# A change to a kernel

A Trainium2 kernel in raw Bass. Each change is traced through the code before it is run; then its result is given, and at the end why.

## The inputs

From the reference program:

~~~python
D_MODEL = 1024
BATCH = 1
SEQ = 1024
DEPTH = 1
DEC_BATCH = 8
DEC_SEQ = 1
PAST_LEN = 2048
PAGE_SIZE = 128
H_A = 8
HD_A = 64
D_A = H_A * HD_A
D_LORA_W = 64
D_LORA_A = 64
D_LORA_G = 128
GN_EPS = 64e-5
H_Q = 8
H_KV = 2
G_Q = H_Q // H_KV
HD_B = 64
D_B = H_Q * HD_B
WINDOW = 128
ATTN_BLOCK = 128
N_KEYS = 128
N_EXPERTS = N_KEYS * N_KEYS
PEER_HEADS = 8
PEER_DKEY = 256
PEER_HALF = PEER_DKEY // 2
PEER_TOPK = 16
PEER_BLOCK = 128
OFF_R = 0
OFF_K = OFF_R + D_A
OFF_V = OFF_K + D_A
OFF_WD = OFF_V + D_A
OFF_AD = OFF_WD + D_LORA_W
OFF_GD = OFF_AD + D_LORA_A
SHIFT_W = OFF_GD + D_LORA_G
OFF_Q = SHIFT_W
OFF_KB = OFF_Q + D_B
OFF_VB = OFF_KB + H_KV * HD_B
OFF_GA = OFF_VB + H_KV * HD_B
OFF_GB = OFF_GA + D_MODEL
D_IN = OFF_GB + D_MODEL
N_MOD = 6
LN_EPS = 1e-5
DEEPNORM_ALPHA = (2.0 * DEPTH) ** 0.25
DEEPNORM_BETA = (8.0 * DEPTH) ** -0.25
NEG_INF = -1e30
kernel_name = 'rwkv7_swa_sink_peer_deepnorm_step'
~~~

The reference program's inputs, by name, type and shape:

~~~text
x_prompt: float32 [1, 1024, 1024]
x_sample: float32 [8, 1, 1024]
state_wkv: float32 [1, 8, 8, 64, 64]
state_shift: float32 [1, 8, 1792]
cache_k_win: float32 [1, 8, 128, 2, 64]
cache_v_win: float32 [1, 8, 128, 2, 64]
c_prompt: float32 [1, 1024]
c_sample: float32 [8, 1024]
ln_in_g: float32 [1024]
ln_in_b: float32 [1024]
w_ada: float32 [1, 1024, 6144]
b_ada: float32 [1, 6144]
w_in: float32 [1, 1024, 4608]
mu_shift: float32 [1, 1792]
rwkv_w0: float32 [1, 512]
rwkv_w2: float32 [1, 64, 512]
rwkv_a0: float32 [1, 512]
rwkv_a2: float32 [1, 64, 512]
rwkv_g2: float32 [1, 128, 512]
rwkv_k_k: float32 [1, 512]
rwkv_k_a: float32 [1, 512]
rwkv_r_k: float32 [1, 8, 64]
rwkv_gn_g: float32 [1, 512]
rwkv_gn_b: float32 [1, 512]
attn_sinks: float32 [1, 8]
w_pa: float32 [1, 512, 1024]
w_pb: float32 [1, 512, 1024]
w_o: float32 [1, 1024, 1024]
ln1_g: float32 [1, 1024]
ln1_b: float32 [1, 1024]
peer_wq: float32 [1, 1024, 2048]
peer_sub_keys: float32 [1, 2, 128, 128]
peer_u: float32 [1, 16384, 1024]
peer_v: float32 [1, 16384, 1024]
ln2_g: float32 [1, 1024]
ln2_b: float32 [1, 1024]
~~~

## The kernel

This version passes the check below. Parts that the changes do not touch are left out, as marked.

~~~python
from contextlib import ExitStack
import concourse.bass as bass
from concourse import mybir
F32 = mybir.dt.float32
F32R = mybir.dt.float32r
BF16 = mybir.dt.bfloat16
U32 = mybir.dt.uint32
ALU = mybir.AluOpType
ACT = mybir.ActivationFunctionType
AX_X = mybir.AxisListType.X
P = 128
D = 1024
KD = D // P
TP = 1024
NS = 8
T = TP + NS
NT = 3
TN = T // NT
HD = 64
NP = 4
NMOD = 48
# ... lines 22 to 24 left out
ALPHA = 2.0 ** 0.25
LN_EPS = 1e-5
GN_EPS = 64e-5
WIN = 128
NB = TP // WIN
NEG = -1e30
NH = 8
TOPK = 16
NKEY = 128
# ... lines 34 to 37 left out
    at = 0
# ... lines 39 to 47 left out
NVEC = _layout(VEC, [("ln_in_g", 8), ("ln_in_b", 8), ("ln_1_g", 8), ("ln_1_b", 8), ("ln_2_g", 8), ("ln_2_b", 8),
                     ("b_ada", NMOD), ("mu", 14), ("w0", 4), ("a0", 4), ("k_k", 4), ("k_a", 4), ("r_k", 4),
                     ("gn_g", 4), ("gn_b", 4)])
SH_M, SC_M, GT_M, SH_F, SC_F, GT_F = (8 * i for i in range(6))
# ... lines 52 to 66 left out
def kernel_program(nc, io):
    with ExitStack() as top:
        def sb(stack, name, shape, dt=F32):
            return stack.enter_context(nc.sbuf_tensor(name, shape, dt))
        def pb(stack, name, shape, dt=F32):
            return stack.enter_context(nc.psum_tensor(name, shape, dt))
        def sm(stack, *names):
            sems = [nc.alloc_semaphore(n) for n in names]
# ... lines 75 to 79 left out
        def sems(stack, *names):
            out = [nc.alloc_semaphore(n) for n in names]
            nc.all_engine_barrier()
            stack.callback(nc.clear_and_free_semaphores, out)
            return out
        consts = sb(top, "consts", [P, NCONST])
        vecs = sb(top, "vecs", [P, NVEC])
        mod = sb(top, "mod", [P, NMOD, 1 + NS])
        env = dict(nc=nc, io=io, sb=sb, pb=pb, sm=sm, sems=sems, consts=consts, vecs=vecs, mod=mod)
# ... lines 89 to 113 left out
        del env["x"], env["h"]
        with ExitStack() as pr:
            for n in ("dh", "dl"):
                env[n] = sb(pr, n, [P, KD, TDN], F32R)
            peer_queries(**env)
            env["sparse"] = Sparse(nc, io, sb, pb, sems, pr, consts)
# ... lines 120 to 128 stand in the diff
def vec(vecs, name, k=None):
    at, n = VEC[name]
    return vecs[:, at:at + n] if k is None else vecs[:, at + k:at + k + 1]
ADA = 256
ADA_FIRST = 8
ADA_REST = NMOD // 2 - ADA_FIRST
class Ada:
    def __init__(self, nc, sb, pb, sems, ph, consts, vecs, mod, c, slab, slots, first, count, tag):
        self.nc, self.consts, self.vecs, self.mod, self.c = nc, consts, vecs, mod, c
# ... lines 138 to 142 left out
        self.cleared, self.summed, self.row_ready, self.turned, self.biased = sems(
            ph, *(f"{n}_{tag}" for n in ("row_cleared", "slab_summed", "ada_row_ready", "ada_row_turned", "ada_biased")))
    def load(self, sp, io, n):
        if n >= self.slots:
            sp.wait_ge(self.summed, n - self.slots + 1)
        sp.dma_start(self.slab[:, n % self.slots], io["w_ada"][n + self.first]).then_inc(self.loaded[n % self.slots], 16)
# ... lines 149 to 163 left out
    def turn(self, pe, n):
# ... lines 165 to 169 left out
    def rows(self, act, n):
# ... lines 171 to 174 left out
    def bias(self, dve, scale_at):
        V = self.nc.vector
        at, size = 2 * self.first, 2 * self.count
# ... lines 178 to 185 left out
def modulation_and_input(nc, io, sb, pb, sm, sems, consts, vecs, mod, x, h, c, **_):
    with ExitStack() as ph:
# ... lines 188 to 192 left out
        x_loaded = (x0, x1, x2)
# ... lines 194 to 208 left out
                    sp.dma_start(io["x_saved"][:, :, t * TN:(t + 1) * TN], norm.tile(t)).then_inc(x_stored, 16)
# ... lines 210 to 234 left out
            def _(dve):
                ada.clear(dve)
                dve.wait_ge(sig_ready, 1)
                nc.vector.tensor_tensor(c[:], c[:], c_sig[:], ALU.mult).then_inc(silu_ready, 1)
                dve.wait_ge(small_loaded, 32)
                norm.centre(dve)
                link = Chain(dve, norm.chain)
                norm.scale_tile(dve, link, 0)
                norm.scale_tile(dve, link, 1)
                ada.bias(dve, SC_M)
                norm.scale_tile(dve, link, 2)
                dve.wait_ge(ada.biased, 2)
                norm.modulate_samples(dve, mod, h, SC_M, SH_M)
# ... lines 248 to 268 left out
class Norm:
    def __init__(self, nc, sb, pb, sm, ph, consts, vecs, x, name):
        self.nc, self.consts, self.vecs, self.x, self.name = nc, consts, vecs, x, name
        self.mean = sb(ph, f"mean_{name}", [P, NT, TN])
        self.rstd = sb(ph, f"rstd_{name}", [P, NT, TN])
        self.square = sb(ph, f"square_{name}", [P, NT, KD, TN])
# ... lines 275 to 282 left out
    def sums(self, out, src):
        for k in range(KD):
            mm = self.nc.tensor.matmul(out[:, 0:TN], col(self.consts, "mean"), src[:, k], start=k == 0, stop=k == KD - 1)
        return mm
    def sum_mean(self, pe, t):
        if t >= 2:
            pe.wait_ge(self.mean_ready, t)
        self.sums(self.mean_ps[t % 2], self.tile(t)).then_inc(self.mean_summed, 1)
# ... lines 291 to 301 left out
    def root(self, act, t):
        act.wait_ge(self.var_summed, t + 2)
        self.nc.scalar.activation(self.rstd[:, t], self.var_ps[t % 2][:, 0:TN], ACT.Sqrt,
                                  bias=col(self.consts, "ln_eps")).then_inc(self.std_ready, 1)
# ... lines 306 to 310 left out
    def scale_tile(self, dve, link, t):
        V = self.nc.vector
# ... lines 313 to 315 left out
        for k in range(KD):
            xk = self.tile(t)[:, k]
            V.tensor_scalar(xk, xk, vec(self.vecs, f"ln_{self.name}_g", k), vec(self.vecs, f"ln_{self.name}_b", k),
                            ALU.mult, ALU.add).then_inc(self.scaled, 1)
    def modulate_prompt(self, act, mod, h, sc, sh):
        for t in range(NT):
            tok = slice(t * TN, min((t + 1) * TN, TP))
            act.wait_ge(self.scaled, (t + 1) * KD + 1)
            for k in range(KD):
                self.nc.scalar.activation(h[:, k, tok], self.x[:, k, tok], ACT.Identity, scale=mod[:, sc + k, 0:1],
                                          bias=mod[:, sh + k, 0:1]).then_inc(self.modulated, 1)
    def modulate_samples(self, dve, mod, h, sc, sh):
        link = Chain(dve, self.modulated_samples)
        V = self.nc.vector
# ... lines 330 to 332 left out
def layernorm(nc, io, sb, pb, sm, consts, vecs, mod, x, name, h=None, modulate=None, out=None, **_):
    with ExitStack() as ph:
        norm = Norm(nc, sb, pb, sm, ph, consts, vecs, x, name)
        stored, = sm(ph, f"stored_{name}")
        with nc.Block() as block:
            @block.tensor
            def _(pe):
                for t in range(NT):
                    norm.sum_mean(pe, t)
                for t in range(NT):
                    norm.sum_square(pe, t)
            @block.scalar
            def _(act):
                for t in range(NT):
                    norm.copy(act, t)
                for t in range(NT):
                    norm.square_tile(act, t)
                for t in range(NT):
                    norm.root(act, t)
                if modulate:
                    norm.modulate_prompt(act, mod, h, *modulate)
            @block.vector
            def _(dve):
                norm.centre(dve)
                link = Chain(dve, norm.chain)
                for t in range(NT):
                    norm.scale_tile(dve, link, t)
                if modulate:
                    norm.modulate_samples(dve, mod, h, *modulate)
            @block.sync
            def _(sp):
                for t in range(NT):
                    tok = slice(t * TN, (t + 1) * TN)
                    sp.wait_ge(norm.scaled, (t + 1) * KD + 1)
                    sp.dma_start((io["x_saved"] if out is None else out)[:, :, tok], norm.tile(t)).then_inc(stored, 16)
                    if modulate:
                        sp.wait_ge(norm.modulated, (t + 1) * KD + 1)
                        if t == NT - 1:
                            sp.wait_ge(norm.modulated_samples, 3)
                        sp.dma_start(io["h_saved"][:, :, tok], h[:, :, tok]).then_inc(stored, 16)
                sp.wait_ge(stored, NT * (32 if modulate else 16) + 1)
def rwkv_inputs(nc, io, sb, pb, sems, consts, vecs, x, h, ya, ob, kt, kh, bh, vt, sgd, pc, ws, **_):
# ... lines 375 to 389 left out
    with ExitStack() as ph:
        w = sb(ph, "w", [P, 3, KD, P])
        w_small = sb(ph, "w_small", [P, NP, P])
        before = sb(ph, "before", [P, 14, NS])
# ... lines 394 to 410 left out
        with nc.Block() as block:
            @block.sync
            def _(sp):
                def load(n):
                    if n >= 3:
                        sp.wait_ge(projected, n - 2)
                    sp.dma_start(w[:, n % 3], io["w_in"][n]).then_inc(w_loaded[n % 3], 16)
# ... lines 418 to 506 left out
            def _(pool):
                for q in range(3):
                    for s in range(2):
                        nc.gpsimd.memset(raw[s][q][:, 0:1], 0.0).then_inc(edges_ready, 1)
# ... lines 511 to 570 left out
        self.nc, self.io, self.h, self.first = nc, io, h, first
# ... lines 572 to 574 left out
        self.loaded, self.summed, self.taken, self.stored = sm(
            ph, *(f"side_{n}_{tag}" for n in ("loaded", "summed", "taken", "stored")))
    def load(self, sp, n):
        sp.wait_ge(self.summed, n * NT + 1)
        sp.dma_start(self.w[:], self.io["w_side"][bass.ds(n + self.first, 1)].rearrange("o p k n -> p (o k) n"))\
            .then_inc(self.loaded, 16)
# ... lines 581 to 593 left out
        for at in products:
# ... lines 595 to 608 left out
def rwkv_scan(nc, io, sb, pb, sm, consts, x, h, ya, kt, kh, bh, vt, pc, **_):
    NL = len(LEVELS)
    with ExitStack() as ph:
        room = x[:].rearrange("p k n -> p (k n)")
        at = [0]
# ... lines 614 to 852 left out
            def _(sp):
                side.transfer(sp, NC)
                sp.wait_ge(state_ready, NC + 2)
                sp.dma_start(io["wkv_prompt_out"], state).then_inc(saved, 16)
                sp.wait_ge(saved, 17)
# ... lines 858 to 861 left out
        state, part, part2 = (room[:, q * n_state:(q + 1) * n_state].rearrange("p (a b c) -> p a b c", a=NP, b=NS)
                              for q in range(3))
        sum_ps = pb(ph, "sum_ps", [P, NP, NS, HD])
        spread_ps = pb(ph, "spread_ps", [P, NP, NS, HD])
        loaded, part_ready, summed, used, state_ready, chain, stored = sm(
            ph, "state_loaded", "part_ready", "part_summed", "sums_used", "new_state", "samples_chain", "new_state_stored")
# ... lines 868 to 872 left out
            def _(sp):
                sp.dma_start(state, io["state_wkv"]).then_inc(loaded, 16)
                sp.wait_ge(state_ready, 2)
                sp.dma_start(io["wkv_sample_out"], state).then_inc(stored, 16)
                sp.wait_ge(stored, 17)
            @block.tensor
            def _(pe):
                for n, (src, out) in enumerate(((part, sum_ps), (part2, spread_ps), (part, sum_ps))):
                    pe.wait_ge(part_ready, n + 2)
                    for p in range(NP):
                        mm = nc.tensor.matmul(out[:, p].rearrange("p a b -> p (a b)"), col(consts, "headsum"),
                                              src[:, p].rearrange("p a b -> p (a b)"), start=True, stop=True)
                    mm.then_inc(summed, 1)
# ... lines 886 to 906 left out
        square, rstd = ([sb(ph, f"gn_{what}{q}", [P, NT, TN]) for q in range(2)] for what in ("square", "rstd"))
# ... lines 908 to 918 left out
            def _(sp):
                sp.dma_start(g2[:], io["g2"]).then_inc(g2_loaded, 16)
                for n in range(ADA_REST):
                    ada.load(sp, io, n)
# ... lines 923 to 1005 left out
            bias = sb(ph, "bias", [P, 2, NH * 2 * WIN])
# ... lines 1007 to 1028 left out
                def _(sp):
                    sp.dma_start(qkv[:, NP:], io["side_saved"][:, NP:6]).then_inc(kv_loaded, 16)
                    sp.dma_start(qkv[:, 0:NP], io["side_saved"][:, 0:NP]).then_inc(q_loaded, 16)
                    sp.dma_start(bias[:], io["att_bias"]).then_inc(loaded, 16)
                    sp.dma_start(sinks[:], io["sinks"]).then_inc(loaded, 16)
                    sp.wait_ge(kv_loaded, 17)
                    sp.dma_start(io["k_win_prompt_out"], qkv[:, 4, TP - WIN:TP]).then_inc(kv_stored, 16)
                    sp.dma_start(io["v_win_prompt_out"], qkv[:, 5, TP - WIN:TP]).then_inc(kv_stored, 16)
                    side.transfer(sp, LEFT)
                    sp.wait_ge(kv_stored, 33)
# ... lines 1039 to 1069 left out
                            mm = nc.tensor.transpose(pt_ps[:, b, 0], vt[:, (4 * r + b) * P:(4 * r + b + 1) * P], col(consts, "ident"))
# ... lines 1071 to 1108 left out
                            mm = nc.tensor.transpose(ot_ps[:, c], o[:, c].rearrange("p a b -> p (a b)"), col(consts, "ident"))
# ... lines 1110 to 1222 left out
                    nc.tensor.transpose(v_ps[:], vt[:, TP:T], col(consts, "ident")).then_inc(pe_step, 1)
                    pe.wait_ge(dve_step, 5)
                    pe.wait_ge(act_step, 2)
                    nc.tensor.transpose(s_ps[:, 0:WIN], s_t[:].rearrange(flat), col(consts, "ident"))
# ... lines 1227 to 1229 left out
                    nc.tensor.transpose(pt_ps[:], s[:, 0:WIN], col(consts, "ident")[0:64, 0:64]).then_inc(pe_step, 1)
                    nc.tensor.transpose(row_ps[:], s[:, WIN:], col(consts, "ident")[0:64, 0:64]).then_inc(pe_step, 1)
# ... lines 1232 to 1287 left out
        gate = sb(ph, "gate", [P, 2, 2, T])
        part = sb(ph, "merge_part", [P, 2, 2, TN])
# ... lines 1290 to 1295 left out
        w_loaded, g_loaded = (w0_loaded, w1_loaded), (g0_loaded, g1_loaded)
# ... lines 1297 to 1299 left out
            def _(sp):
                with sp.Fori(0, KD // TURN) as i:
                    for m in range(TURN):
                        s = m % 2
                        sp.wait_ge(w_free, i * TURN + m + 2)
                        sp.dma_start(w[:, s].rearrange("p q k n -> p (q k n)"), io["w_merge"][bass.ds(i * TURN + m, 1)].rearrange("o p k n -> p (o k n)"))\
                            .then_inc(w_loaded[s], 16)
                        sp.dma_start(gate[:, s], io["side_saved"][:, bass.ds(i * (2 * TURN) + (2 * m + 6), 2), :])\
                            .then_inc(g_loaded[s], 16)
                sp.dma_start(x[:], io["x_saved"]).then_inc(x_back, 16)
                sp.wait_ge(x_back, 17)
# ... lines 1311 to 1325 left out
            def _(act):
                with act.Fori(0, KD // TURN) as i:
                    for m in range(TURN):
                        act.wait_ge(g_loaded[m % 2], i * (TURN * 8) + (m // 2 * 16 + 17))
                        nc.scalar.activation(gate[:, m % 2], gate[:, m % 2], ACT.Sigmoid).then_inc(gates_ready, 1)
                        for n in range(m * NT, (m + 1) * NT):
                            act.wait_ge(used, i * (TURN * NT) + (n + SETS + 2))
                            nc.scalar.activation(mh[:, bass.ds(i * TURN + m, 1), n % NT * TN:(n % NT + 1) * TN],
                                                 whole[:, n % 2].unsqueeze(1), ACT.Copy).then_inc(high, 1)
# ... lines 1335 to 1367 left out
        (u0, u1, self.high_ready, self.split, self.summed, self.ready, s0, s1) = sm(
            ph, *(f"{n}_{tag}" for n in ("w0_loaded", "w1_loaded", "w_high_ready", "w_split", "product_summed",
                                         "product_ready", "product0_stored", "product1_stored")))
        self.loaded, self.stored = (u0, u1), (s0, s1)
    def load(self, sp, n, slot):
        sp.wait_ge(self.split, n + 2)
        sp.dma_start(self.raw[:, slot], self.w[bass.ds(n + self.first, 1)].rearrange("o p k n -> p (o k) n"))\
            .then_inc(self.loaded[slot], 16)
# ... lines 1376 to 1408 left out
            def _(sp):
                for s in range(2):
                    mixed.load(sp, s, s)
                with sp.Fori(0, KD // 2 - 1) as i:
                    for s in range(2):
                        mixed.load(sp, i * 2 + (s + 2), s)
            @block.gpsimd
            def _(pool):
                pool.sem_inc(mixed.split, 2)
                with pool.Fori(0, KD // 2) as i:
                    for s in range(2):
                        mixed.split_low(pool, i * 2 + s, s)
            @block.tensor
            def _(pe):
                pe.sem_inc(mixed.summed, 2)
                with pe.Fori(0, KD // 2) as i:
                    for s in range(2):
                        for t in range(NT):
                            mixed.multiply(pe, i * 2 + s, s, t)
            @block.scalar
            def _(act):
                with act.Fori(0, KD // 2) as i:
                    for s in range(2):
                        mixed.split_high(act, i * 2 + s, s, i)
# ... lines 1433 to 1450 left out
TSP = 512
TDN = TP - TSP
TS = TSP + NS
SAMPLES = TSP // P
# ... lines 1455 to 1473 left out
        rows = sb(ph, "rows", [P, 2, KD, P])
# ... lines 1475 to 1482 left out
        HALF = KD // 2
        def members(i):
            return (i * P, P) if i < SAMPLES else (TSP, NS)
# ... lines 1486 to 1488 left out
                def load(n):
                    if n >= 2:
                        sp.wait_ge(w_low, n - 1)
                    sp.dma_start(raw[:, n % 2], io["peer_wq"][n]).then_inc(w_loaded[n % 2], 16)
# ... lines 1493 to 1539 left out
            def _(pool):
                for n in range(COUNT):
                    pool.wait_ge(w_high, n + 1)
                    if n >= 2:
                        pool.wait_ge(summed, n - 1)
                    nc.gpsimd.tensor_tensor(wl[:, n % 2], raw[:, n % 2], wh[:, n % 2].bitcast(F32), ALU.subtract)\
                        .then_inc(w_low, 1)
# ... lines 1547 to 1593 left out
RU, RV = 4, 8
GRP = 4
NSTEP = 4
U_SAMPLES = TSP
V_SAMPLES = TSP
class Sparse:
    def __init__(self, nc, io, sb, pb, sems, ph, consts):
        self.nc, self.io, self.consts = nc, io, consts
# ... lines 1602 to 1604 left out
        self.gate = sb(ph, "pick_gate", [P, SAMPLES, P])
# ... lines 1606 to 1615 left out
        self.ff = sb(ph, "ff_out", [P, 2, 512])
        self.ff_ps = pb(ph, "ff_ps", [P, 2, 512])
# ... lines 1618 to 1624 left out
        V = self.nc.vector
# ... lines 1626 to 1668 left out
        V = self.nc.vector
# ... lines 1670 to 1704 left out
        self.nc.tensor.transpose(ps, self.weight[:], col(self.consts, "ident")).then_inc(self.w_turned, 1)
# ... lines 1706 to 1730 left out
        for half in range(2):
# ... lines 1732 to 1750 left out
        self.m, self.sparse, self.i = m, sparse, i
        self.samples = sparse and i == SAMPLES
        self.at = i * P if sparse else TS + i * P
        self.n = NS if self.samples else P
SELECT = [Kind(m, k == "S", i) for m, (k, i) in enumerate(
    [("S", 0), ("S", 1), ("S", 2), ("D", 0), ("S", 3), ("D", 1), ("D", 2), ("S", 4), ("D", 3)])]
NSEL = len(SELECT)
NQ = 2 * NH
# ... lines 1759 to 1775 left out
        self.picked, self.turned, self.weighted = {}, {}, {}
        self.stage = {}
        self.rows_at = {0: 0.0}
        self.now = 0.0
        self.step = 0
# ... lines 1781 to 1819 left out
    def weights(self, now, out, turn=True):
        for i, (what, at) in list(self.stage.items()):
# ... lines 1822 to 1844 left out
    def done(self):
        return self.gv * GRP >= self.total_v
# ... lines 1847 to 1851 left out
    for kind in SELECT:
        m = kind.m
        for step in range(STEPS):
# ... lines 1855 to 1866 left out
    now = pe = 0.0
    piece = 0
# ... lines 1869 to 1928 left out
    feed.now = now
    return out
def peer_up(nc, io, sb, pb, sems, consts, dh, dl, sparse, feed, **_):
    order = plan_up(feed)
    fills = {}
# ... lines 1934 to 1936 left out
    with ExitStack() as ph:
# ... lines 1938 to 1957 left out
        top = sb(ph, "top", [P, NH, TOPK])
# ... lines 1959 to 1963 left out
        slot = sb(ph, "slot", [P, 3, NH, TOPK])
# ... lines 1965 to 1980 left out
        with nc.Block(no_gpsimd_drain=True) as block:
# ... lines 1982 to 2019 left out
            def _(pool):
                for e in order:
                    if e[0] == "gather_u":
                        sparse.gather_u(pool, e[1])
                    elif e[0] == "gather_v":
                        sparse.gather_v(pool, e[1])
            @block.tensor
            def _(pe):
                ident = col(consts, "ident")
# ... lines 2029 to 2032 left out
                for e in order:
# ... lines 2034 to 2044 left out
                    elif e[0] == "scores":
                        _, m, half = e
# ... lines 2047 to 2083 left out
            def _(act):
                S = nc.scalar
                for e in order:
# ... lines 2087 to 2098 left out
                    elif e[0] == "scores":
                        _, m, half = e
# ... lines 2101 to 2132 left out
            def _(dve):
                link = Link(dve, chain)
                V = nc.vector
                def select(kind):
# ... lines 2137 to 2168 left out
                    for a0, a1, nb, at in ((0, AFIRST, TOPK, 0), (AFIRST, TOPK, AFIRST, EARLY)):
                        part = [n, NH, a1 - a0, nb]
# ... lines 2171 to 2250 left out
                for e in order:
# ... lines 2252 to 2260 left out
                    elif e[0] == "gates":
                        g = e[1]
                        d = g // NGRP
                        if g % NGRP == 0:
                            turn = next(k.m for k in SELECT if not k.sparse and k.i == d)
# ... lines 2266 to 2288 left out
                        sparse.weigh(dve, e[1])
GR = 2
PAIRS = NKEY // GR
GLOAD = 8
GWAIT = 2
# ... lines 2294 to 2308 stand in the diff
            now += feed.groups(now, out) * 0.5
            cost = feed.dots(now, out)
            if not cost:
                return
            now += cost * 0.5
    for p in range(PAIRS):
        for q, block in enumerate(BLOCKS):
# ... lines 2316 to 2320 left out
            if p + 1 < PAIRS and q in (2, 5):
                c = (p + 1) * GR + q // 4
                out += [("low_v", c), ("low_w", c)]
                if c + 2 < NKEY:
                    out.append(("load_v", c + 2))
            out.append(("piece", p, q, block))
            if q in (1, 4):
                out.append(("add", p, BLOCKS[q - 1]))
# ... lines 2329 to 2343 stand in the diff
        vh = dh[:].rearrange("p (s r k) n -> p s r (k n)", s=2, r=GR)
        vl = dl[:].rearrange("p (s r k) n -> p s r (k n)", s=2, r=GR)
        hid = sb(ph, "hidden_back", [P, 2, TDN])
        g = sb(ph, "g_back", [P, 2, TDN // (GS), GLOAD, GS])
# ... lines 2348 to 2365 stand in the diff
                        if c == 0:
                            sp.dma_start(g[:, 0], io["gates"][:, :, 0:GLOAD]).then_inc(g_loaded[0], 16)
                        if cut >= 0 and s < NKEY // GLOAD:
                            if s >= 2:
                                sp.wait_ge(weighted, (s - 1) * GLOAD)
                            b = slice(cut * (TDN // GS) // GCUTS, (cut + 1) * (TDN // GS) // GCUTS)
                            sp.dma_start(g[:, s % 2, b], io["gates"][:, b, s * GLOAD:(s + 1) * GLOAD])\
                                .then_inc(g_loaded[s % 2], 16)
                        if c >= 2:
                            sp.wait_ge(weighted, c - 1)
                        sp.dma_start(hid[:, c % 2], io["hidden_saved"][c]).then_inc(h_loaded[c % 2], 16)
                        if c >= 2:
                            sp.wait_ge(v_low, c - 1)
                        sp.dma_start(v_raw[:, c % 2], io["v"][c * NKEY:(c + 1) * NKEY]).then_inc(v_loaded[c % 2], 16)
                    elif e[0] == "rows":
# ... lines 2381 to 2391 stand in the diff
                    if e[0] == "gather_u":
                        sparse.gather_u(pool, e[1])
                    elif e[0] == "gather_v":
                        sparse.gather_v(pool, e[1])
            @block.scalar
            def _(act):
                S = nc.scalar
                for e in order:
                    if e[0] == "split_v":
# ... lines 2401 to 2405 left out
                        S.activation(vh[:, s, r], v_raw[:, c % 2], ACT.Copy).then_inc(v_high, 1)
                    elif e[0] == "weigh_v":
                        c = e[1]
                        s, r = c // GR % 2, c % GR
                        act.wait_ge(weighted, c + 1)
                        if c // GR >= 2:
                            act.wait_ge(kept, c // GR - 1)
                        S.activation(wh[:, s, r], prod[:, c % 2], ACT.Copy).then_inc(w_high, 1)
                    elif e[0] == "gelu":
                        sparse.gelu(act, e[1])
                    elif e[0] == "turn_weights":
# ... lines 2417 to 2425 stand in the diff
                    if e[0] == "piece":
                        _, p, q, m = e
                        if q == 0:
                            pe.wait_ge(v_low, GR * (p + 1))
                            pe.wait_ge(w_low, GR * (p + 1))
                        whole = m >= KEPT
                        if whole and fills[e[:3]]:
                            pe.wait_ge(taken, fills[e[:3]])
                        ps = turn_ps if whole else kept_ps[m]
                        for r in range(GR):
                            for v, w in ((vh, wh), (vh, wl), (vl, wh)):
                                start = r == 0 and v is vh and w is wh
                                stop = r == GR - 1 and v is vl
                                mm = nc.tensor.matmul(ps[:], v[:, p % 2, r, m * P:(m + 1) * P], w[:, p % 2, r],
                                                      start=start and (whole or p == 0),
                                                      stop=stop and (whole or p == PAIRS - 1))
                        if whole:
# ... lines 2443 to 2448 stand in the diff
                        sparse.turn(pe, e[1], turn_ps[:, 0:P])
                    elif e[0] == "combine":
                        sparse.combine(pe, e[1])
# ... lines 2452 to 2460 stand in the diff
                        dve.wait_ge(h_loaded[c % 2], 16 * (c // 2 + 1))
                        if c % GLOAD == 0:
                            s = c // GLOAD
                            dve.wait_ge(g_loaded[s % 2], 16 * GCUTS * (s // 2) + (16 if s % 2 == 0 else 16 * GCUTS))
                        if c >= 2:
                            dve.wait_ge(w_low, c - 1)
                        V.tensor_tensor(prod[:, c % 2].rearrange("p (b t) -> p b t", t=GS),
                                        hid[:, c % 2].rearrange("p (b t) -> p b t", t=GS),
                                        g[:, c // GLOAD % 2, :, c % GLOAD], ALU.mult).then_inc(weighted, 1)
                    elif e[0] == "low_v":
# ... lines 2471 to 2475 left out
                        V.tensor_tensor(vl[:, s, r], v_raw[:, c % 2], vh[:, s, r].bitcast(F32), ALU.subtract)\
                            .then_inc(v_low, 1)
                    elif e[0] == "low_w":
                        c = e[1]
                        s, r = c // GR % 2, c % GR
                        dve.wait_ge(w_high, c + 1)
                        V.tensor_tensor(wl[:, s, r], prod[:, c % 2], wh[:, s, r].bitcast(F32), ALU.subtract)\
                            .then_inc(w_low, 1)
                    elif e[0] == "add":
                        _, p, m = e
# ... lines 2486 to 2567 stand in the diff
    def put(name, a):
        at, n = CONST[name]
        t[:, at:at + n] = a
    i64 = np.eye(HD)
    blocks = np.kron(np.eye(2), np.ones((HD, HD)))
# ... lines 2573 to 2591 left out
def _host_inputs(v):
# ... lines 2593 to 2606 left out
    vecs = np.zeros((P, NVEC), np.float32)
    for name, src in (("ln_in_g", "ln_in_g"), ("ln_in_b", "ln_in_b"), ("ln_1_g", "ln1_g"), ("ln_1_b", "ln1_b"),
                      ("ln_2_g", "ln2_g"), ("ln_2_b", "ln2_b"), ("b_ada", "b_ada"), ("mu", "mu_shift"),
                      ("w0", "rwkv_w0"), ("a0", "rwkv_a0"), ("k_k", "rwkv_k_k"), ("k_a", "rwkv_k_a"),
                      ("r_k", "rwkv_r_k"), ("gn_g", "rwkv_gn_g"), ("gn_b", "rwkv_gn_b")):
        at, n = VEC[name]
# ... lines 2613 to 2657 left out
def kernel(**inputs):
# ... lines 2659 to 2662 left out
    arrays = _host_inputs(inputs)
    io = {n: nc.dram_tensor("in_" + n, a.shape, mybir.dt.from_np(a.dtype), kind="ExternalInput").ap()
          for n, a in arrays.items()}
    io["x_saved"] = nc.dram_tensor("x_saved", [P, KD, T], F32, kind="Internal").ap()
    io["side_saved"] = nc.dram_tensor("side_saved", [P, SIDE, T], F32, kind="Internal").ap()
# ... lines 2668 to 2674 stand in the diff
    io["hidden_saved"] = nc.dram_tensor("hidden_saved", [NKEY, P, TDN], F32, kind="Internal").ap()
    for n, shape in _OUTS.items():
        io[n] = nc.dram_tensor("out_" + n, shape, F32, kind="ExternalOutput").ap()
    kernel_program(nc, io)
    r = run_bass_kernel_spmd(nc, [{"in_" + n: a for n, a in arrays.items()}], core_ids=[0]).results[0]
    def rows(a):
# ... lines 2681 to 2690 left out
~~~

## The check

Each version is built for the chip and then run in the instruction-level simulator with its race detector on. The run must end, and the outputs must be finite and agree with the reference within bounds. A version can fail by a data race, a semaphore race, a deadlock, NaN or inf, wrong values, a read of memory that it has not written, or a refusal by the build. The simulator fills memory that was never written with NaN and refuses most reads of bytes that still belong to an earlier tile.

## Change 1, to the kernel above

~~~diff
--- before.py
+++ after.py
@@ -120,9 +120,6 @@
             env["feed"] = Feed(UP_INTERVAL)
             peer_up(**env)
             peer_down(**env)
-        env["x"] = sb(top, "x_back", [P, KD, T])
-        peer_output(**env)
-        layernorm(**env, name="2", out=io["y_out"])
 def col(consts, name):
     at, n = CONST[name]
     return consts[:, at:at + n]
@@ -2294,15 +2291,40 @@
 GCUTS = GLOAD - GWAIT
 KEPT = 5
 BLOCKS = (5, 0, 1, 6, 2, 3, 7, 4)
+TL = 256
+ENDS = (("s", 0, TL, 0), ("s", TL, TL, TL), ("s", TSP, NS, TP), ("d", 0, TL, TSP), ("d", TL, TL, TSP + TL))
+SPARSE_ENDS = 3
+ON_DVE = 5
 def plan_down(feed):
     out = []
     POSITION = 1.5
     now, feed.interval = feed.now, DOWN_INTERVAL
+    later = []
+    folded = 0
     out += [("load_v", 0), ("load_v", 1)]
     for c in range(GR):
         out += [("split_v", c), ("weigh_v", c), ("low_v", c), ("low_w", c), ("load_v", c + 2)]
+    def ends(turn):
+        nonlocal folded
+        while folded <= SAMPLES and feed.step >= (folded * NSTEP + NSTEP if folded < SAMPLES else SAMPLES * NSTEP + 1):
+            later.append((now + 6.0, ("back", folded)))
+            later.append((now + 13.0, ("fold", folded, 0)))
+            later.append((now + 15.0, ("fold", folded, 1)))
+            folded += 1
+            if folded > SAMPLES:
+                later.append((now + 16.0, ("load_dense",)))
+                at = now + 18.0
+                for group in ((0, 1), (2,)):
+                    for stage in range(5):
+                        for t in group:
+                            later.append((at, ("end", t, stage)))
+                            at += 2.5
+                later.append((at, ("alpha",)))
+        while later and later[0][0] <= now and (turn or later[0][1][0] != "fold"):
+            out.append(later.pop(0)[1])
     def sparse_work(turn):
         nonlocal now
+        ends(turn)
         while True:
             feed.issue(now, out)
             feed.weights(now, out, turn)
@@ -2329,15 +2351,18 @@
             now += POSITION
             sparse_work(q in (1, 2, 4, 5))
     out.append(("add", PAIRS - 1, BLOCKS[6]))
-    while not feed.done():
+    while not feed.done() or later or folded <= SAMPLES:
         now += 1.0
         sparse_work(True)
+    out += [("join", m) for m in BLOCKS]
+    for stage in range(5):
+        out += [("end", t, stage) for t in (3, 4)]
     return out
-def peer_down(nc, io, sb, pb, sems, consts, dh, dl, sparse, feed, **_):
+def peer_down(nc, io, sb, pb, sems, consts, vecs, mod, dh, dl, sparse, feed, **_):
     order = plan_down(feed)
     fills = {}
     for e in order:
-        if e[0] == "turn_weights" or (e[0] == "piece" and e[3] >= KEPT):
+        if e[0] in ("turn_weights", "fold") or (e[0] == "piece" and e[3] >= KEPT):
             fills[e[:3]] = len(fills)
     with ExitStack() as ph:
         v_raw = sb(ph, "v_raw", [P, 2, D])
@@ -2348,18 +2373,40 @@
         prod = sb(ph, "weighted_hidden", [P, 2, TDN])
         wh = sb(ph, "w_high", [P, 2, GR, TDN], F32R)
         wl = sb(ph, "w_low", [P, 2, GR, TDN], F32R)
-        acc = sb(ph, "acc", [P, KD, TDN])
+        acc = sb(ph, "acc", [P, KD - KEPT, TDN])
+        xs = sb(ph, "x_sparse", [P, KD, TS])
+        rows = sb(ph, "ff_back", [P, 2, KD, P])
+        part = sb(ph, "ff_part", [P, KD // 2, P])
+        rstd = sb(ph, "rstd_2", [P, 2, TL])
+        xd = sparse.v[:, 0:RV // 2].rearrange("p r d -> p (r d)").rearrange("p (k n) -> p k n", k=KD)
+        square = sparse.v[:, RV // 2:].rearrange("p r d -> p (r d)").rearrange("p (s k n) -> p s k n", s=2, k=KD)
+        HALF = KD // 2
         kept_ps = [pb(ph, f"kept_ps{m}", [P, TDN]) for m in range(KEPT)]
         turn_ps = pb(ph, "turn_ps", [P, TDN])
-        (v0, v1, h0, h1, g0, g1, v_high, v_low, weighted, w_high, w_low, summed, taken, cleared, kept, kept_taken,
-         stored) = sems(
+        (v0, v1, h0, h1, g0, g1, v_high, v_low, weighted, w_high, w_low, summed, taken, cleared, kept, last_summed,
+         xs_loaded, xd_loaded, r0, r1, ff_turned, ff_scaled, ff_added, dense_scaled, joined, ln_mean, ln_centred, ln_squared, ln_var,
+         ln_root, ln_inverted, ln_multiplied, ln_scaled, ln_scaled_act, y_stored) = sems(
             ph, "v0_loaded", "v1_loaded", "h0_loaded", "h1_loaded", "g0_loaded", "g1_loaded", "v_high", "v_low", "weighted",
-            "w_high", "w_low", "turn_summed", "turn_taken", "acc_cleared", "pair_summed", "kept_taken", "acc_stored")
-        v_loaded, h_loaded, g_loaded = (v0, v1), (h0, h1), (g0, g1)
+            "w_high", "w_low", "turn_summed", "turn_taken", "acc_cleared", "pair_summed", "last_summed",
+            "xs_loaded", "xd_loaded", "rows0_loaded", "rows1_loaded", "ff_turned", "ff_scaled", "ff_added", "dense_scaled", "joined",
+            "ln_mean", "ln_centred", "ln_squared", "ln_var", "ln_root", "ln_inverted", "ln_multiplied", "ln_scaled", "ln_scaled_act",
+            "y_stored")
+        v_loaded, h_loaded, g_loaded, r_loaded = (v0, v1), (h0, h1), (g0, g1), (r0, r1)
+        def members(i):
+            return (i * P, P) if i < SAMPLES else (TSP, NS)
+        def end_tile(t):
+            which, at, n, _ = ENDS[t]
+            return (xs if which == "s" else xd)[:, :, at:at + n]
+        def end_ps(t, bank):
+            n = ENDS[t][2]
+            return sparse.ff_ps[:, bank, t % 2 * TL:t % 2 * TL + n]
         with nc.Block(no_gpsimd_drain=True) as block:
             @block.sync
             def _(sp):
                 for e in order:
+                    if e == ("load_v", 2):
+                        sp.dma_start(xs[:, :, 0:TSP], io["x_saved"][:, :, 0:TSP]).then_inc(xs_loaded, 16)
+                        sp.dma_start(xs[:, :, TSP:TS], io["x_saved"][:, :, TP:T]).then_inc(xs_loaded, 16)
                     if e[0] == "load_v":
                         c = e[1]
                         s, cut = c // GLOAD + 1, c % GLOAD - GWAIT
@@ -2381,11 +2428,25 @@
                         sparse.load_rows(sp, e[1])
                     elif e[0] == "take":
                         sparse.store(sp, e[1])
-                sp.wait_ge(kept_taken, KEPT)
-                sp.wait_ge(cleared, 3 + 3 * PAIRS)
-                sp.dma_start(io["acc_saved"], acc[:]).then_inc(stored, 16)
-                sp.wait_ge(stored, 16)
+                    elif e[0] == "back":
+                        i = e[1]
+                        at, n = members(i)
+                        sp.wait_ge(sparse.ff_stored, 64 * (NSTEP * (i + 1) if i < SAMPLES else NSTEP * SAMPLES + 1))
+                        if i >= 2:
+                            sp.wait_ge(ff_turned, 2 * (i - 1))
+                        sp.dma_start(rows[0:n, i % 2], io["ff_rows"][at:at + n].rearrange("p (k n) -> p k n", k=KD))\
+                            .then_inc(r_loaded[i % 2], 16)
+                    elif e[0] == "load_dense":
+                        sp.wait_ge(sparse.v_used, (V_SAMPLES + NS) // GRP)
+                        sp.dma_start(xd, io["x_saved"][:, :, TSP:TP]).then_inc(xd_loaded, 16)
+                    elif e[0] == "end" and e[2] == 4:
+                        t = e[1]
+                        _, _, n, at = ENDS[t]
+                        sp.wait_ge(ln_scaled, ON_DVE * (t + 1))
+                        sp.wait_ge(ln_scaled_act, (KD - ON_DVE) * (t + 1))
+                        sp.dma_start(io["y_out"][:, :, at:at + n], end_tile(t)).then_inc(y_stored, 16)
                 sp.wait_ge(sparse.ff_stored, 64 * (SAMPLES * NSTEP + 1))
+                sp.wait_ge(y_stored, 16 * len(ENDS))
             @block.gpsimd
             def _(pool):
                 for e in order:
@@ -2417,9 +2478,30 @@
                         sparse.spread(act, e[1], turn_ps[:, 0:P], taken)
                     elif e[0] == "take":
                         sparse.take(act, e[1])
-                act.wait_ge(kept, PAIRS)
-                for m in range(KEPT):
-                    S.activation(acc[:, m], kept_ps[m][:], ACT.Copy).then_inc(kept_taken, 1)
+                    elif e[0] == "alpha":
+                        act.wait_ge(xd_loaded, 16)
+                        for m in BLOCKS:
+                            S.activation(xd[:, m], xd[:, m], ACT.Copy, scale=ALPHA).then_inc(dense_scaled, 1)
+                    elif e[0] == "end" and e[2] == 2:
+                        t = e[1]
+                        act.wait_ge(ln_centred, t + 1)
+                        act.wait_ge(sparse.v_used, (V_SAMPLES + NS) // GRP)
+                        if t >= 2:
+                            act.wait_ge(ln_var, t - 1)
+                        S.activation(square[:, t % 2, :, 0:ENDS[t][2]], end_tile(t), ACT.Square).then_inc(ln_squared, 1)
+                    elif e[0] == "end" and e[2] == 3:
+                        t = e[1]
+                        act.wait_ge(ln_var, t + 1)
+                        if t >= 2:
+                            act.wait_ge(ln_multiplied, t - 1)
+                        S.activation(rstd[:, t % 2, 0:ENDS[t][2]], end_ps(t, 1), ACT.Sqrt, bias=col(consts, "ln_eps")).then_inc(ln_root, 1)
+                    elif e[0] == "end" and e[2] == 4:
+                        t = e[1]
+                        act.wait_ge(ln_multiplied, t + 1)
+                        for k in range(ON_DVE, KD):
+                            xk = end_tile(t)[:, k]
+                            S.activation(xk, xk, ACT.Identity, scale=vec(vecs, "ln_2_g", k), bias=vec(vecs, "ln_2_b", k))\
+                                .then_inc(ln_scaled_act, 1)
             @block.tensor
             def _(pe):
                 for e in order:
@@ -2443,6 +2525,37 @@
                             mm.then_inc(summed, 1)
                         elif q == len(BLOCKS) - 1:
                             mm.then_inc(kept, 1)
+                        elif p == PAIRS - 1:
+                            mm.then_inc(last_summed, 1)
+                    elif e[0] == "fold":
+                        _, i, f = e
+                        n = members(i)[1]
+                        if fills[e[:3]]:
+                            pe.wait_ge(taken, fills[e[:3]])
+                        pe.wait_ge(r_loaded[i % 2], 16 * (i // 2 + 1))
+                        for k in range(HALF):
+                            mm = nc.tensor.transpose(turn_ps[:, k * P:k * P + n], rows[0:n, i % 2, f * HALF + k],
+                                                     col(consts, "ident")[0:n, 0:n])
+                        mm.then_inc(ff_turned, 1)
+                    elif e[0] == "end" and e[2] in (0, 3):
+                        t = e[1]
+                        if e[2] == 0:
+                            pe.wait_ge(sparse.ff_taken, SAMPLES * NSTEP + 1)
+                            if t < SPARSE_ENDS:
+                                pe.wait_ge(ff_added, 2 * (SAMPLES + 1))
+                            else:
+                                pe.wait_ge(joined, KD)
+                            if t >= 2:
+                                pe.wait_ge(ln_centred, t - 1)
+                            src, bank, done = end_tile(t), 0, ln_mean
+                        else:
+                            pe.wait_ge(ln_squared, t + 1)
+                            if t >= 2:
+                                pe.wait_ge(ln_root, t - 1)
+                            src, bank, done = square[:, t % 2, :, 0:ENDS[t][2]], 1, ln_var
+                        for k in range(KD):
+                            mm = nc.tensor.matmul(end_ps(t, bank), col(consts, "mean"), src[:, k], start=k == 0, stop=k == KD - 1)
+                        mm.then_inc(done, 1)
                     elif e[0] == "turn_weights":
                         if fills[e[:3]]:
                             pe.wait_ge(taken, fills[e[:3]])
@@ -2452,9 +2565,9 @@
             @block.vector
             def _(dve):
                 V = nc.vector
-                for m in range(KEPT, KD):
+                for m in range(KD - KEPT):
                     V.memset(acc[:, m], 0.0).then_inc(cleared, 1)
-                sums = 0
+                sums = kept_joined = 0
                 for e in order:
                     if e[0] == "weigh_v":
                         c = e[1]
@@ -2486,82 +2599,62 @@
                         sums += 1
                         dve.wait_ge(summed, sums)
                         dve.wait_ge(cleared, 3 + max(0, sums - 3))
-                        V.tensor_tensor(acc[:, m], acc[:, m], turn_ps[:], ALU.add).then_inc(cleared, 1)
+                        V.tensor_tensor(acc[:, m - KEPT], acc[:, m - KEPT], turn_ps[:], ALU.add).then_inc(cleared, 1)
                         dve.wait_ge(cleared, 3 + sums)
                         dve.sem_inc(taken, 1)
                     elif e[0] == "dot":
                         sparse.dot(dve, e[1])
                     elif e[0] == "weigh":
                         sparse.weigh(dve, e[1])
-def peer_output(nc, io, sb, pb, sems, consts, mod, x, **_):
-    with ExitStack() as ph:
-        acc = sb(ph, "acc_back", [P, KD, TDN])
-        ff = sb(ph, "ff_sparse", [P, KD, TS])
-        rows = sb(ph, "ff_back", [P, 2, KD, P])
-        turn_ps = [pb(ph, f"ff_turn_ps{s}", [P, 4, P]) for s in range(4)]
-        x_loaded, acc_loaded, r0, r1, turned, scaled, weighed, added = sems(
-            ph, "peer_x_loaded", "acc_loaded", "rows0_loaded", "rows1_loaded", "ff_turned", "ff_scaled", "acc_weighed", "ff_added")
-        r_loaded = (r0, r1)
-        HALF = KD // 2
-        def members(i):
-            return (i * P, P) if i < SAMPLES else (TSP, NS)
-        with nc.Block() as block:
-            @block.sync
-            def _(sp):
-                def load(i):
-                    at, n = members(i)
-                    if i >= 2:
-                        sp.wait_ge(turned, 2 * (i - 1))
-                    sp.dma_start(rows[0:n, i % 2], io["ff_rows"][at:at + n].rearrange("p (k n) -> p k n", k=KD))\
-                        .then_inc(r_loaded[i % 2], 16)
-                load(0)
-                load(1)
-                sp.dma_start(acc[:], io["acc_saved"]).then_inc(acc_loaded, 16)
-                sp.dma_start(x[:], io["x_saved"]).then_inc(x_loaded, 16)
-                for i in range(2, SAMPLES + 1):
-                    load(i)
-            @block.tensor
-            def _(pe):
-                for i in range(SAMPLES + 1):
-                    at, n = members(i)
-                    pe.wait_ge(r_loaded[i % 2], 16 * (i // 2 + 1))
-                    for f in range(2):
-                        slot = (2 * i + f) % 4
-                        if 2 * i + f >= 4:
-                            pe.wait_ge(scaled, 2 * i + f - 3)
-                        for k in range(HALF):
-                            mm = nc.tensor.transpose(turn_ps[slot][:, k, 0:n], rows[0:n, i % 2, f * HALF + k],
-                                                     col(consts, "ident")[0:n, 0:n])
-                        mm.then_inc(turned, 1)
-            @block.scalar
-            def _(act):
-                S = nc.scalar
-                act.wait_ge(acc_loaded, 16)
-                for k in range(KD):
-                    S.activation(acc[:, k], acc[:, k], ACT.Identity, scale=mod[:, GT_F + k, 0:1]).then_inc(weighed, 1)
-            @block.vector
-            def _(dve):
-                V = nc.vector
-                for i in range(SAMPLES + 1):
-                    at, n = members(i)
-                    for f in range(2):
+                    elif e[0] == "fold":
+                        _, i, f = e
+                        at, n = members(i)
                         k = slice(f * HALF, (f + 1) * HALF)
-                        g = slice(GT_F + f * HALF, GT_F + (f + 1) * HALF)
-                        gate = mod[:, g, 0:1].to_broadcast([P, HALF, n]) if i < SAMPLES else mod[:, g, 1:]
-                        dve.wait_ge(turned, 2 * i + f + 1)
-                        V.tensor_tensor(ff[:, k, at:at + n], turn_ps[(2 * i + f) % 4][:, :, 0:n], gate, ALU.mult)\
-                            .then_inc(scaled, 1)
-                dve.wait_ge(x_loaded, 16)
-                dve.wait_ge(scaled, 2 * (SAMPLES + 1))
-                for k in range(KD):
-                    V.scalar_tensor_tensor(x[:, k, 0:TSP], x[:, k, 0:TSP], ALPHA, ff[:, k, 0:TSP], ALU.mult, ALU.add)\
-                        .then_inc(added, 1)
-                V.scalar_tensor_tensor(x[:, :, TP:T], x[:, :, TP:T], ALPHA, ff[:, :, TSP:TS], ALU.mult, ALU.add)\
-                    .then_inc(added, 1)
-                for k in range(KD):
-                    dve.wait_ge(weighed, k + 1)
-                    V.scalar_tensor_tensor(x[:, k, TSP:TP], x[:, k, TSP:TP], ALPHA, acc[:, k], ALU.mult, ALU.add)\
-                        .then_inc(added, 1)
+                        g_at = slice(GT_F + f * HALF, GT_F + (f + 1) * HALF)
+                        gate = mod[:, g_at, 0:1].to_broadcast([P, HALF, n]) if i < SAMPLES else mod[:, g_at, 1:]
+                        dve.wait_ge(ff_turned, 2 * i + f + 1)
+                        if 2 * i + f:
+                            dve.wait_ge(ff_added, 2 * i + f)
+                        V.tensor_tensor(part[:, :, 0:n], turn_ps[:].rearrange("p (k n) -> p k n", k=HALF)[:, :, 0:n], gate, ALU.mult)\
+                            .then_inc(ff_scaled, 1)
+                        dve.wait_ge(ff_scaled, 2 * i + f + 1)
+                        dve.sem_inc(taken, 1)
+                        dve.wait_ge(xs_loaded, 32)
+                        V.scalar_tensor_tensor(xs[:, k, at:at + n], xs[:, k, at:at + n], ALPHA, part[:, :, 0:n], ALU.mult, ALU.add)\
+                            .then_inc(ff_added, 1)
+                    elif e[0] == "join":
+                        m = e[1]
+                        if m >= KEPT:
+                            src = acc[:, m - KEPT]
+                        else:
+                            src = kept_ps[m][:]
+                            kept_joined += 1
+                            if kept_joined < KEPT:
+                                dve.wait_ge(last_summed, kept_joined)
+                            else:
+                                dve.wait_ge(kept, PAIRS)
+                        dve.wait_ge(dense_scaled, KD)
+                        V.scalar_tensor_tensor(xd[:, m], src, mod[:, GT_F + m, 0:1], xd[:, m], ALU.mult, ALU.add).then_inc(joined, 1)
+                    elif e[0] == "end" and e[2] == 1:
+                        t = e[1]
+                        n = ENDS[t][2]
+                        dve.wait_ge(ln_mean, t + 1)
+                        V.tensor_tensor(end_tile(t), end_tile(t), end_ps(t, 0).unsqueeze(1).to_broadcast([P, KD, n]), ALU.subtract)\
+                            .then_inc(ln_centred, 1)
+                    elif e[0] == "end" and e[2] == 4:
+                        t = e[1]
+                        n = ENDS[t][2]
+                        r = rstd[:, t % 2, 0:n]
+                        dve.wait_ge(ln_root, t + 1)
+                        V.reciprocal(r, r).then_inc(ln_inverted, 1)
+                        dve.wait_ge(ln_inverted, t + 1)
+                        V.tensor_tensor(end_tile(t), end_tile(t), r.unsqueeze(1).to_broadcast([P, KD, n]), ALU.mult)\
+                            .then_inc(ln_multiplied, 1)
+                        dve.wait_ge(ln_multiplied, t + 1)
+                        for k in range(ON_DVE):
+                            xk = end_tile(t)[:, k]
+                            V.tensor_scalar(xk, xk, vec(vecs, "ln_2_g", k), vec(vecs, "ln_2_b", k), ALU.mult, ALU.add)\
+                                .then_inc(ln_scaled, 1)
 def _consts():
     import numpy as np
     t = np.zeros((P, NCONST), np.float32)
@@ -2668,7 +2761,6 @@
     io["h_saved"] = nc.dram_tensor("h_saved", [P, KD, T], F32, kind="Internal").ap()
     io["h_rows"] = nc.dram_tensor("h_rows", [TS, D], F32, kind="Internal").ap()
     io["ff_rows"] = nc.dram_tensor("ff_rows", [TS, D], F32, kind="Internal").ap()
-    io["acc_saved"] = nc.dram_tensor("acc_saved", [P, KD, TDN], F32, kind="Internal").ap()
     io["gates"] = nc.dram_tensor("gates_saved", [P, TDN * NKEY + GPAD], F32, kind="Internal").ap()[:, 0:TDN * NKEY]\
         .rearrange("p (b k t) -> p b k t", b=TDN // GS, t=GS)
     io["query_saved"] = nc.dram_tensor("query_saved", [2 * NH, P, T], F32, kind="Internal").ap()
~~~

### Trace

1. The hunks in order.
- `kernel_program`: drops `x_back`, `peer_output` and the last `layernorm`.
- Constants `TL = 256`, `ENDS` (five token ranges), `SPARSE_ENDS`, `ON_DVE`; `plan_down` gains `back`, `fold`, `load_dense`, `end`, `alpha`.
- Plan tail: `join` per block, then `end` for t = 3, 4 stage by stage; `fold` enters `fills`.
- Allocation: `acc` shrinks to 3 blocks; new `xs`, `rows`, `part`, `rstd`; `xd` and `square` alias `sparse.v`; `end_ps` slices `sparse.ff_ps`; 35 semaphores; `xs` loads on SP.
- SP: `back`, `load_dense`, the `y_out` store; the `acc_saved` store goes.
- ACT: `alpha`, Square, Sqrt, scaling of k = 5..7.
- PE: `last_summed`, fold transposes into `turn_ps`, mean and variance matmuls.
- DVE: memset over 3 blocks.
- DVE: `acc` index, fold, join, centre, scale; `peer_output` deleted.
- Host: `acc_saved` removed.

2. Build. The tuple has 16 + 9 + 10 = 35 variables and `sems` receives 35 names. PSUM holds five `kept_ps`, `turn_ps` and two banks of `ff_ps`: 8 banks, none added. SBUF per partition grows by 16640 + 8192 + 2048 + 2048 − 10240 = 18688 bytes; the other allocations are left out, so no total can be formed. The declaration of `sparse.v` is also left out. With RV = 8 rows of D = 1024, each half has 4096 elements, which is 8 × 512 for `xd` and 2 × 8 × 256 for `square`. Each new DVE instruction has at most one PSUM tensor input (`turn_ps`, `kept_ps[m]` or `end_ps`), and the `y_out` DMA reads SBUF.

3. Folds into `turn_ps`. Can a fold overwrite an untaken sum? PE waits `taken >= fills[e[:3]]`, the count of all earlier fills, and DVE raises `taken` after `dve.wait_ge(ff_scaled, 2 * i + f + 1)`. Folds are released only when `turn` holds (q in 1, 2, 4, 5), where the `add` of blocks 5 and 6 has been emitted; the placing of block 7's add inside the loop is left out. For `rows`: i = 0 waits `r_loaded[0] >= 16`, i = 3 waits `r_loaded[1] >= 32`, i = 4 waits `r_loaded[0] >= 48`, and reloading for i = 4 waits `ff_turned >= 6`, both halves of i = 2. `part` is rewritten only after `ff_added >= 2 * i + f`. `xs_loaded >= 32` needs both loads in full. Whether every `take` precedes its `back` on SP depends on `feed.step`, which is left out.

4. Join. At p = 63 the kept pieces at q = 1, 2, 4, 5 (blocks 0 to 3) give `last_summed` 1 to 4, and q = 7 (block 4) gives `kept = 64`. The joins meet kept blocks in order 0, 1, 2, 3, 4, so `kept_joined` 1 to 4 matches and the fifth waits on `kept`. `acc[:, m - KEPT]` is complete because each add ends with `dve.wait_ge(cleared, 3 + sums)`. `xd` is written by `load_dense` after `v_used >= 130`, scaled after `xd_loaded >= 16`, and read after `dense_scaled >= 8`. The removed waits on `kept_taken`, `stored`, `acc_loaded` and `weighed` guarded only buffers that are gone.

5. Layernorm chain on SBUF. The mean matmul waits `ff_added >= 10` or `joined >= 8`; centring waits `ln_mean`; Square waits `ln_centred`; the multiply follows `ln_root`, hence the Square's read. `square[:, t % 2]` is reused after `ln_var >= t - 1` and `rstd[:, t % 2]` after `ln_multiplied >= t - 1`. The store for t = 4 waits `ln_scaled >= 25` and `ln_scaled_act >= 15`, the full totals. `ENDS` covers output columns 0:512, 1024:1032 and 512:1024, all 1032 tokens.

6. Layout of `end_ps`. `ff_ps` is `[P, 2, 512]` fp32, so each index of the middle axis is one 2 KiB bank. `sparse.ff_ps[:, bank, t % 2 * TL:t % 2 * TL + n]` places even t in columns 0:256 and odd t in 256:512 of the same bank, on all 128 partitions. Does the second group's `start` spoil the first? The Trainium skill, PSUM — Partial Sum Buffer, states that matmuls complete in program order and that a first matmul clears bits, not data. Each group of eight ends before the next starts, so the sums survive.

7. Do two engines meet in one bank? That page also warns that a PE write and a VectorE or ScalarE read of one bank and quadrant collide even at disjoint columns, so guards must go by bank. The tail order is end(3,0), end(4,0), end(3,1), end(4,1), and so on, with no other event between.
- PE end(3,0) writes bank 0, columns 256:512, and raises `ln_mean` to 4.
- PE end(4,0) waits `ff_taken >= 17`, `joined >= 8` and `ln_centred >= 3`. All are met: the last concerns t = 2, centred long before. It writes bank 0, columns 0:256.
- DVE end(3,1) waits only `ln_mean >= 4`, then reads bank 0, columns 256:512.
DVE's read is released by the completion of end(3,0); PE's end(4,0) simply follows end(3,0) in PE's program order. PE does not wait for `ln_centred >= 4`, and DVE does not wait for `ln_mean >= 5`. Eight matmuls into bank 0 run unordered against a DVE read of bank 0.

8. Bank 1 in the tail. PE end(4,3) waits `ln_squared >= 5` and `ln_root >= 3`; ACT's Sqrt for t = 3 waits `ln_var >= 4` and `ln_multiplied >= 2`. The Sqrt raises `ln_root` to 4, which that matmul group never waits for. This is a second unordered pair, PE write against ACT read.

9. The earlier group (0, 1). For t = 1 the `t >= 2` waits are skipped, so end(1,0) is free against DVE end(0,1), and end(1,3) against the Sqrt of t = 0. These events are 2.5 apart in plan time; an `add` or a q = 0 wait falling between might order them by chance, depending on timing lines left out. For t = 2, `ln_centred >= 1` leaves DVE's read for t = 1 uncovered by its own wait. The conflicts between t = 0 and t = 1 are possible and would come first.

10. Weighing. Counts, shapes and SBUF dependencies close; space and the SP order of `back` rest on omitted lines and show no fault in print. The bank sharing in `end_ps` is unordered on every schedule for t = 3, 4, and possibly already for t = 0, 1. The forecast is a PSUM bank conflict on `ff_ps`, reported as a data race. A pass would need the detector to accept disjoint columns of one bank.

Verdict before the run: it fails with a data race (chance of passing: 22 in 100).

### Result

The version failed with a data race.

~~~text
PsumBankConflict: PSUM bank conflict (core 0): Activation READ(ff_ps) and the earlier PE WRITE(ff_ps) both use PSUM bank 1, partitions 0-31, and nothing orders them: the earlier instruction is PE instruction #15076 and engine Activation is only synchronized with PE instructions through #15060.
Prior Instruction I-28626 :  PE Matmult out=[dt.float32@ff_ps_set+768:[[1024, 128], [1, 256]]] in=[dt.float32@v_rows_set+6912:[[8192, 128], [1, 256]], dt.float32@consts_set+320:[[1308, 128], [1, 128]]] start_tensor_calc=False stop_tensor_calc=False tile_size=(128, 128) tile_position=(0, 0) 
Current Instruction I-23974 : ACT Activation wait:S[ln_var]>=1 out=[dt.float32@rstd_2_set:[[512, 128], [1, 256]]] in=[dt.float32@ff_ps_set+512:[[1024, 128], [1, 256]], dt.float32@consts_set+1306:[[1308, 128], [1, 1]], 1, 0] func=ActivationFunctionType.Sqrt  update:S[ln_root]++1
~~~

## Trying a fix

Step 9 found this: PE's write at `ff_ps_set+768` is t = 1's variance, ACT's read at `+512` t = 0's Sqrt. Each PE group needs its predecessor's read finished; both banks share the slip. Sparse tiles must also run singly, or these waits likely deadlock behind an intervening `add`.

~~~diff
--- before.py
+++ after.py
@@ -2315,5 +2315,5 @@
                 later.append((now + 16.0, ("load_dense",)))
                 at = now + 18.0
-                for group in ((0, 1), (2,)):
+                for group in ((0,), (1,), (2,)):
                     for stage in range(5):
                         for t in group:
@@ -2546,11 +2546,11 @@
                             else:
                                 pe.wait_ge(joined, KD)
-                            if t >= 2:
-                                pe.wait_ge(ln_centred, t - 1)
+                            if t:
+                                pe.wait_ge(ln_centred, t)
                             src, bank, done = end_tile(t), 0, ln_mean
                         else:
                             pe.wait_ge(ln_squared, t + 1)
-                            if t >= 2:
-                                pe.wait_ge(ln_root, t - 1)
+                            if t:
+                                pe.wait_ge(ln_root, t)
                             src, bank, done = square[:, t % 2, :, 0:ENDS[t][2]], 1, ln_var
                         for k in range(KD):
~~~

Before each group PE now waits for every earlier read of that bank: `ln_centred >= t` or `ln_root >= t`. For t = 0 to 2 the read stands earlier in the plan. In the tail, DVE centres t = 3 and ACT takes its root without needing the blocked group. Fifteen sparse stages and the allocations stay unchanged. The main risk is a later fault in the dense join or the tail, which this run never reached. Chance of passing: 85 in 100.

The patched version passed the check.

The pass confirms that the two waits with the split group order the `ff_ps` accesses; it tests no hunk alone, and the patched version was not run on a chip. The fault is cured. Given up is the interleaving of t = 0 and t = 1. "must also run singly" is too strong: it is enough that each bank's read stands before the next write of it in the plan, and the tail, where no other event stands between, does without even that. The likely deadlock was never run, and whether an `add` falls between those stages rests on left-out lines.

## Why change 1 failed

The rule is from the Trainium skill, PSUM — Partial Sum Buffer: two engines in one bank and quadrant at the same time collide even at disjoint columns. On a chip an overlap raises `PSUM_COLLISION` and the reader mostly gets wrong data, so the harm is real (not run). Before the change, the final layernorm alternated its tiles over two entries of `self.mean_ps`, and likewise of `self.var_ps`. They likely lie in separate banks, where a wait from `t >= 2`, as in `sum_mean`, is enough.

The trace in hindsight. Steps 6 and 7 decided it by reading the middle axis of `ff_ps` as the bank and applying the bank rule. Step 9 named the reported pair, but only as possible; the result shows that nothing ordered it. The tail pairs of steps 7 and 8 come later than that pair, and in the patched version the waits on `ln_centred >= t` and `ln_root >= t` order them too. Steps 2, 3 and 9 rested on left-out lines. The printed row step 8192 confirms step 2's size for `sparse.v`, and the build and the patched version settle space and the order of `back` for the simulator.

To carry over. When a change packs several matmul results into one PSUM tensor, map each slice to its 2 KiB bank. Then check that any two accesses to the same bank and quadrant by different engines among TensorE, ScalarE and VectorE, reads and writes alike, are ordered, including the first trips where an `if t >= 2` guard skips the wait.
